# A change to a kernel

A Trainium2 kernel in raw Bass. Each change is traced through the code before it is run; then its result is given, and at the end why.

## The inputs

From the reference program:

~~~python
D_MODEL = 1024
BATCH = 1
SEQ = 512
DEPTH = 1
DEC_BATCH = 8
DEC_SEQ = 4
PAST_LEN = 4096
PAGE_SIZE = 128
MIX_WIDTH = D_MODEL
POOL_WIDTH = MIX_WIDTH // 2
POOL_WINDOWS = (2, 4, 8, 16)
POOL_GROUPS = len(POOL_WINDOWS)
POOL_GROUP_DIM = POOL_WIDTH // POOL_GROUPS
POOL_BUF = max(POOL_WINDOWS) - 1
SGU_WIDTH = MIX_WIDTH - POOL_WIDTH
SGU_HEADS = 4
SGU_HEAD_DIM = SGU_WIDTH // SGU_HEADS
CHUNK = 128
IN_WIDTH = POOL_WIDTH + 2 * SGU_WIDTH
N_EXPERTS = 32
TOP_K = 4
D_FF = D_MODEL
SWIGLU_LIMIT = 7.0
SWIGLU_ALPHA = 1.702
MOE_BLOCK = 128
PLE_DIM = 256
RMS_EPS = 1e-6
LN_EPS = 1e-5
kernel_name = "hybrid_pool_sgu_moe_decoder_step"
_drawn_inputs = setup_inputs
def setup_inputs(seed: int = 0) -> dict:
    key = jax.random.key(seed)
    ks = jax.random.split(key, 32)
    f32 = jnp.float32
    nrm = lambda k, shape, scale: jax.random.normal(k, shape, f32) * scale
    return {
        "x_prompt": nrm(ks[0], (BATCH, SEQ, D_MODEL), 1.0),
        "x_sample": nrm(ks[1], (DEC_BATCH, DEC_SEQ, D_MODEL), 1.0),
        "state_pool": nrm(ks[2], (DEPTH, DEC_BATCH, POOL_BUF, POOL_WIDTH), 1.0),
        "p_prompt": nrm(ks[3], (DEPTH, BATCH, SEQ, PLE_DIM), 1.0),
        "p_sample": nrm(ks[4], (DEPTH, DEC_BATCH, DEC_SEQ, PLE_DIM), 1.0),
        "norm_mix": 1.0 + nrm(ks[5], (DEPTH, D_MODEL), 0.01),
        "w_in": nrm(ks[6], (DEPTH, D_MODEL, IN_WIDTH), D_MODEL ** -0.5),
        "w_pool": nrm(ks[7], (DEPTH, POOL_GROUPS, POOL_GROUP_DIM, POOL_GROUP_DIM), POOL_GROUP_DIM ** -0.5),
        "pool_scale": 1.0 + nrm(ks[8], (DEPTH, POOL_GROUPS, POOL_GROUP_DIM), 0.1),
        "sgu_ln_g": 1.0 + nrm(ks[9], (DEPTH, SGU_HEADS, SGU_HEAD_DIM), 0.01),
        "sgu_ln_b": nrm(ks[10], (DEPTH, SGU_HEADS, SGU_HEAD_DIM), 0.01),
        "sgu_w": nrm(ks[11], (DEPTH, SGU_HEADS, CHUNK, CHUNK), CHUNK ** -0.5),
        "sgu_b": 1.0 + nrm(ks[12], (DEPTH, SGU_HEADS, CHUNK), 0.1),
        "w_out": nrm(ks[13], (DEPTH, MIX_WIDTH, D_MODEL), MIX_WIDTH ** -0.5),
        "norm_ffn": 1.0 + nrm(ks[14], (DEPTH, D_MODEL), 0.01),
        "w_router": nrm(ks[15], (DEPTH, D_MODEL, N_EXPERTS), D_MODEL ** -0.5),
        "b_router": nrm(ks[16], (DEPTH, N_EXPERTS), 0.01),
        "w_up": nrm(ks[17], (DEPTH, N_EXPERTS, D_MODEL, 2 * D_FF), D_MODEL ** -0.5),
        "b_up": nrm(ks[18], (DEPTH, N_EXPERTS, 2 * D_FF), 0.01),
        "w_down": nrm(ks[19], (DEPTH, N_EXPERTS, D_FF, D_MODEL), D_FF ** -0.5),
        "b_down": nrm(ks[20], (DEPTH, N_EXPERTS, D_MODEL), 0.01),
        "w_ple_gate": nrm(ks[21], (DEPTH, D_MODEL, D_MODEL), D_MODEL ** -0.5),
        "w_ple_proj": nrm(ks[22], (DEPTH, PLE_DIM, D_MODEL), PLE_DIM ** -0.5),
        "norm_final": 1.0 + nrm(ks[23], (D_MODEL,), 0.01),
    }
def setup_inputs(seed=0):
    import zlib
    import numpy as np
    out = dict(_drawn_inputs(seed))
    spreads = {}
    factors = {'sgu_ln_g': 19.588,
     'sgu_ln_b': 65.024,
     'b_up': 8.0,
     'b_down': 59.875,
     'norm_final': 194.799,
     'norm_mix': 2.748,
     'norm_ffn': 10.959,
     'b_router': 8.0}
    for name, (base, spread) in spreads.items():
        noise = np.random.default_rng([zlib.crc32(name.encode()), seed]).standard_normal(out[name].shape)
        drawn = base * np.exp(spread * noise) if base else spread * noise
        out[name] = __import__('jax').numpy.asarray(drawn.astype(out[name].dtype))
    for name, factor in factors.items():
        out[name] = (out[name] * factor).astype(out[name].dtype)
    return out
~~~

## The kernel

This version passes the check below. Parts that the changes do not touch are left out, as marked.

~~~python
from contextlib import ExitStack
import concourse.bass as bass
from concourse import mybir
F32 = mybir.dt.float32
F32R = mybir.dt.float32r
I32 = mybir.dt.int32
U32 = mybir.dt.uint32
ALU = mybir.AluOpType
ACT = mybir.ActivationFunctionType
AX = mybir.AxisListType
P = 128
RING = 6
SPLIT = 3
# ... lines 14 to 19 left out
def build(nc, x_prompt, x_sample, state_pool, p_prompt, p_sample, norm_mix, w_in, w_pool, pool_scale,
# ... lines 21 to 23 left out
    SEQ, D = x_prompt.shape[1:]
    DB, DS = x_sample.shape[:2]
    NS = DB * DS
    T = SEQ + NS
    TT = SEQ // P + 1
    LAST = TT - 1
    NT = [P] * LAST + [NS]
    PW = state_pool.shape[3]
    PB = state_pool.shape[2]
    G = PW // P
    WINDOWS = (2, 4, 8, 16)
    KD = D // P
    IN = w_in.shape[2]
    SG = (IN - PW) // 2
    E = w_router.shape[2]
    FF = w_down.shape[2]
# ... lines 40 to 44 left out
    LEAD = 16
# ... lines 46 to 54 left out
    with ctx:
        def sb(name, shape, dt=F32, scope=ctx):
            return scope.enter_context(nc.sbuf_tensor(name, shape, dt))
        def sem(name):
            return ctx.enter_context(nc.semaphore(name))
        ident = sb("ident", [P, P])
        resid = sb("resid", [P, TT, D])
# ... lines 62 to 66 left out
        block_expert = sb("block_expert", [P, NBLK])
        block_expert_i = sb("block_expert_i", [P, NBLK], I32)
        over_i = sb("over_i", [P, 1], I32)
        cur_block = sb("cur_block", [P, 1])
# ... lines 71 to 76 stand in the diff
        half_neg = sb("half_neg", [P, 16])
        x_rows = sb("x_rows", [P, D])
        picks = sb("picks", [P, TT, P])
        same_block = sb("same_block", [P, TT, E])
        in_block = sb("in_block", [P, 2, TT, E])
        tok_slot = sb("tok_slot", [P, 2, TT])
        junk_b = sb("junk_b", [P, NBLK])
        rows = sb("rows", [P, 4], U32)
        rows_tmp = sb("rows_tmp", [P, 3], U32)
        token_of = sb("token_of", [P, 1], U32)
# ... lines 87 to 92 stand in the diff
            w_v_sb = sb("w_v_sb", [P, KD, SG], scope=s)
# ... lines 94 to 100 stand in the diff
        x2T_hi = sb("x2T_hi", [P, 2, KD, P], F32R)
        x2T_lo = sb("x2T_lo", [P, 2, KD, P], F32R)
# ... lines 103 to 112 stand in the diff
                v_sb = sb("v_sb", [P, TT, SG], scope=s2)
                sumA = sb("sumA", [P, EXT], scope=s2)
                sumB = sb("sumB", [P, EXT], scope=s2)
                diff = sb("diff", [P, T], scope=s2)
                gated = sb("gated", [P, T], scope=s2)
            w_proj_sb = sb("w_proj_sb", [P, KP, D], scope=s)
            p_sb = sb("p_sb", [P, TT, PD], scope=s)
            pT = sb("pT", [P, KP, T], scope=s)
            chosen_row = sb("chosen_row", [P, TT, TOPK, E], scope=s)
            with ExitStack() as s2:
                w_pool_sb = sb("w_pool_sb", [P, G, P], scope=s2)
                sgu_w_sb = sb("sgu_w_sb", [P, G, P], scope=s2)
                wsT = sb("wsT", [P, G, P], scope=s2)
# ... lines 126 to 158 left out
            before = sb("before", [P, P], scope=s)
# ... lines 160 to 175 left out
        with ExitStack() as s:
            w_hi = sb("w_hi", [P, SPLIT, 2 * FF], F32R, scope=s)
            w_lo = sb("w_lo", [P, SPLIT, 2 * FF], F32R, scope=s)
# ... lines 179 to 188 left out
        with ExitStack() as s:
            gate_lo = sb("gate_lo", [P, KD, D], F32R, scope=s)
            gate = sb("gate", [P, 2, D], scope=s)
            out_rows = sb("out_rows", [P, 2, D], scope=s)
            gain_f = sb("gain_f", [P, D], scope=s)
            sb("aT_and_y_rows", [P, 3, D], scope=s)
            gate_hi = [sb(f"gate_hi{i}", [P, 2, D], F32R, scope=s) for i in range(2)]
            sb("bias_picks", [P, 2, P], scope=s)
            gate_hi += [sb("gate_hi2", [P, 2, D], F32R, scope=s), gate_hi3]
# ... lines 198 to 203 stand in the diff
        ps = ctx.enter_context(nc.psum_tensor("ps", [P, 8, 512], F32))
        START = [("xT", 0), ("v", 0), ("xT", 1), ("xT", 2), ("v", 1), ("xT", 3), ("xT", 4), ("v", 2), ("misc", 0), ("v", 3),
                 ("blockw", 0), ("v", 4)]
        assert TT == 5
        JOBS = [(name, "A" if name[0] in ("xT", "v") else "V") for name in START]
        JOBS += [(("z", g), "A") for g in range(G)] + [(("newpool", 0), "A")]
        for g in range(G):
            JOBS += [(("u", g), "A"), (("pool", g), "V"), (("gating", g), "V")]
        for t in range(TT + 2):
            if t < TT:
                JOBS.append((("out", t), "V"))
            if t == LAST:
                JOBS += [(("pT", i), "A") for i in range(TT)]
# ... lines 217 to 223 left out
        JOB = {name: n for n, (name, _) in enumerate(JOBS)}
        EMPTIED = {}
# ... lines 226 to 228 left out
        s_job = sem("job_filled")
        s_emptied = {"A": sem("job_emptied_act"), "V": sem("job_emptied_dve")}
        def bank(name, b=0):
            return ps[:, 2 * (JOB[name] % 4) + b, :]
        def banks(name):
            n = 2 * (JOB[name] % 4)
            return ps[:, n:n + 2, :]
        def job_free(pe, name):
            n = JOB[name]
            if n >= 4:
                old, who = JOBS[n - 4]
                pe.wait_ge(s_emptied[who], EMPTIED[old])
# ... lines 241 to 247 stand in the diff
        s_resid0 = sem("resid_tail_zeroed")
        s_sq = sem("squares_summed")
        s_var = sem("variances")
# ... lines 251 to 255 left out
        s_wpart = sem("mask_parts")
# ... lines 257 to 260 left out
        s_sum = sem("window_sums")
        s_diff = sem("diffs")
        s_mix = sem("mix_written")
# ... lines 264 to 269 left out
        s_bias = sem("bias_table")
# ... lines 271 to 289 left out
        s_atp = sem("activation_transposed")
        s_ahi = sem("aT_hi_ready")
        s_alo = sem("aT_lo_ready")
# ... lines 293 to 298 stand in the diff
        s_x2h = sem("x2T_hi_ready")
        s_x2l = sem("x2T_lo_ready")
        s_ghi = sem("gate_weights_hi")
# ... lines 302 to 340 left out
        def gate_product(pe, t):
# ... lines 342 to 346 left out
            for b in range(2):
                cols = slice(b * 512, (b + 1) * 512)
# ... lines 349 to 354 left out
            for b in range(2):
                for k in range(KD):
                    mm = pe.matmul(ps[:, 2 * (t % 2) + b, :], x2T_lo[:, t % 2, k, :],
                                   gate_hi[k // 2][:, k % 2, b * 512:(b + 1) * 512], start=False, stop=(k == KD - 1),
                                   skip_group_check=True)
            mm.then_inc(s_gmm, 1)
        block = ctx.enter_context(nc.Block())
        @block.sync
        def _(sp):
            def load(dst, src, name):
                sp.dma_start(dst, src).then_inc(ld[name], 16)
# ... lines 366 to 375 left out
            sp.dma_start(resid[0:NS, LAST, :], x_sample.rearrange("b s d -> (b s) d")).then_inc(s_x[LAST], 16)
            load(sgu_w_sb[:], sgu_w[0].rearrange("h i j -> i h j"), "sgu")
            load(state_sb[0:DB * PB, :], state_pool[0].rearrange("b r c -> (b r) c"), "state")
            load(scale4[:], pool_scale[0], "state")
            load(ln_g[:], sgu_ln_g.rearrange("a h i -> (a h i)").partition_broadcast(P), "ln")
            load(ln_b[:], sgu_ln_b.rearrange("a h i -> (a h i)").partition_broadcast(P), "ln")
            for k in range(0, KD, 4):
                load(w_z_sb[:, k:k + 4, :], w_in_v[:, k:k + 4, 0:PW], "w_z")
            load(w_pool_sb[:], w_pool[0].rearrange("g c d -> c g d"), "pool_w")
            load(sgu_bias[:].rearrange("p h i -> p (h i)"), sgu_b.rearrange("a h i -> (a h i)").partition_broadcast(P), "small")
            load(gain2[:], norm_ffn[0].partition_broadcast(P), "gain2")
            load(w_router_sb[:], w_router[0].rearrange("(k p) e -> p k e", p=P), "router")
            load(b_router_sb[:], b_router, "router")
            for k in range(0, KD, 4):
# ... lines 390 to 399 stand in the diff
                    if STEP_CHUNKS * J + s >= RING:
                        wait_hi(sp, J, s - RING)
                        wait_lo(sp, J, s - RING)
# ... lines 403 to 406 left out
                sp.wait_ge(s_job, JOB[("out", LAST)] + 1)
# ... lines 408 to 425 left out
            sp.wait_ge(s_mix, 2 * G)
# ... lines 427 to 430 left out
            for t in range(TT):
                sp.wait_ge(s_xn, TT + t + 1)
                sp.dma_start(xn_dram[t * P:t * P + NT[t], :], xn[0:NT[t], t % 2, :]).then_inc(s_xrow[t], 16)
# ... lines 434 to 456 left out
            sp.dma_start(gain_f[:], norm_final.partition_broadcast(P)).then_inc(ld["gain_f"], 16)
            sp.wait_ge(s_scat, 16 * n_over + 16 * E)
            y4 = y4_dram.rearrange("(t k) d -> t (k d)", k=TOPK)
            for t in range(TT):
# ... lines 461 to 465 left out
                for h in range(2):
                    sp.dma_start(raw[0:NT[t], i + h, :], y4[t * P:t * P + NT[t], h * 2 * D:(h + 1) * 2 * D]).then_inc(s_yk[t % YB][h], 16)
            for t in range(TT):
                sp.wait_ge(s_orow, t + 1)
                dst = y_prompt[0, t * P:(t + 1) * P, :] if t < LAST else y_sample.rearrange("b s d -> (b s) d")
                sp.dma_start(dst, out_rows[0:NT[t], t % 2, :]).then_inc(s_ost[t % 2], 16)
# ... lines 472 to 475 left out
        def _(pool):
            chain = [0]
            def link(ins):
                chain[0] += 1
# ... lines 480 to 486 stand in the diff
                               pattern=[[-1, P]], channel_multiplier=1).then_inc(s_ident, 1)
            pool.wait_ge(s_const, 1)
            for t in range(TT):
                pool.wait_ge(s_var, t + 1)
                pool.tensor_tensor(rstd1[:, t:t + 1], var1[:, t:t + 1], half_neg[:, 0:1], ALU.pow).then_inc(s_rstd, 1)
            pool.wait_ge(ld["sgu"], 16)
            pool.affine_select(out=sgu_w_sb[:], in_=sgu_w_sb[:], compare_op=ALU.is_ge, fill=0.0, base=0,
                               pattern=[[0, G], [-1, P]], channel_multiplier=1).then_inc(s_wpart, 1)
            link(pool.memset(same_seq[:], 1.0))
            link(pool.affine_select(out=same_seq[:], in_=same_seq[:], compare_op=ALU.is_ge, fill=0.0, base=0,
# ... lines 497 to 505 stand in the diff
                           allow_small_or_imprecise_dtypes=True))
            for g, w in enumerate(WINDOWS):
# ... lines 508 to 533 left out
            for g in range(G):
                job_emptied = EMPTIED[("z", g)]
                pool.wait_ge(s_emptied["A"], job_emptied)
                pool.wait_ge(s_emptied["V"], EMPTIED[("misc", 0)])
                src = ext[:, g, :]
                if g >= 1:
                    pool.wait_ge(s_diff, g)
                for i in range(g + 1):
# ... lines 542 to 544 left out
                    ins = pool.tensor_tensor(dst[:, lo:EXT], src[:, lo:EXT], src[:, lo - sh:EXT - sh], ALU.add)
                    if i < g:
                        link(ins)
# ... lines 548 to 553 stand in the diff
                pool.tensor_tensor(rstd2[:, t:t + 1], var2[:, t:t + 1], half_neg[:, 0:1], ALU.pow).then_inc(s_rstd, 1)
            last_token = pool.to_reg(T - 1)
            last_row = pool.to_reg(T * TOPK - 1)
            def gather(u):
                found, used = (u + 1, u) if isinstance(u, int) else (pool.to_reg(u + 1), pool.to_reg(u))
                pool.wait_ge(s_xzero, 1)
# ... lines 560 to 564 left out
                pool.indirect_dma_start(x_rows[:], None, xn_dram[:, :],
# ... lines 566 to 574 left out
            def lo_part(J, s):
                wait_split_used(pool, s_lused, J, s)
                wait_hi(pool, J, s)
                pool.tensor_tensor(w_lo[:, s % SPLIT, :], raw[:, s % RING, :], w_hi[:, s % SPLIT, :].bitcast(F32),
                                   ALU.subtract).then_inc(s_lo["P"], 1)
# ... lines 580 to 612 left out
            for t in range(TT):
                pool.wait_ge(s_var3, t + 1)
                pool.tensor_tensor(rstd3[:, t:t + 1], var3[:, t:t + 1], half_neg[:, 0:1], ALU.pow).then_inc(s_rstd3, 1)
        @block.scalar
        def _(act):
            act.dma_start(gain[:], norm_mix[0].partition_broadcast(P)).then_inc(ld["gain"], 16)
# ... lines 619 to 626 left out
            for what, t in START:
                if what == "xT":
                    job_filled(act, ("xT", t))
                    act.activation(xT[:, :, t * P:(t + 1) * P],
                                   banks(("xT", t)).rearrange("p a (b n) -> p (a b) n", n=P),
                                   ACT.Copy).then_inc(s_emptied["A"], 1)
                    for ts in {0: (1, 2, 3), 1: (4,)}.get(t, ()):
                        square1(ts)
# ... lines 635 to 647 stand in the diff
            job_filled(act, ("newpool", 0))
            act.activation(pool_rows[0:PB, :], bank(("newpool", 0))[0:PB, :], ACT.Copy).then_inc(s_achain, 1)
            act.activation(pool_rows_s[0:NS, :], bank(("newpool", 0), 1)[0:NS, :], ACT.Copy).then_inc(s_emptied["A"], 1)
            act.wait_ge(s_achain, 1)
            act.dma_start(new_pool_prompt[0, 0], pool_rows[0:PB, :]).then_inc(s_out, 16)
            act.wait_ge(s_emptied["A"], EMPTIED[("newpool", 0)])
            for b in range(DB):
                act.dma_start(new_pool_sample[0, b, PB - DS:PB, :], pool_rows_s[b * DS:(b + 1) * DS, :]).then_inc(s_out, 16)
# ... lines 656 to 663 stand in the diff
            act.wait_ge(s_out, 16 * STORES)
            for i in range(2):
                act.dma_start(bias_raw[i * E:(i + 1) * E, 0:2 * FF], b_up[0]).then_inc(ld["bias"], 16)
                act.dma_start(bias_raw[i * E:(i + 1) * E, 2 * FF:], b_down[0]).then_inc(ld["bias"], 16)
            def square2(t):
                act.wait_ge(s_emptied["V"], EMPTIED[("out", t)])
                act.wait_ge(s_sq, TT + t)
                act.activation(junk[:], resid[:, t, :], ACT.Square, accum_out=sq2[:, t:t + 1]).then_inc(s_sq, 1)
            def bias_high():
                act.wait_ge(ld["bias"], 64)
                act.activation(bias_hl[0:2 * E, :], bias_raw[0:2 * E, :], ACT.Copy).then_inc(s_bias_hi, 1)
            def p_transposed(t):
                job_filled(act, ("pT", t))
                n = NT[t]
                act.activation(pT[:, :, t * P:t * P + n],
                               bank(("pT", t))[:, 0:KP * P].rearrange("p (k n) -> p k n", n=P)[:, :, 0:n],
                               ACT.Copy).then_inc(s_emptied["A"], 1)
            def ple_out(t):
                job_filled(act, ("ple", t))
                act.activation(ple[0:NT[t], t, :], banks(("ple", t))[0:NT[t]].rearrange("p a n -> p (a n)"),
                               ACT.Copy).then_inc(s_emptied["A"], 1)
            square2(0)
            for t in range(TT):
# ... lines 687 to 693 left out
                if t == LAST:
                    act.wait_ge(s_bias, 2)
                    ple_out(0)
                if t >= 2:
                    act.wait_ge(s_job, JOB[("logits", t - 2)] + 1)
                job_filled(act, ("h2T", t))
                act.activation(h2T[:, t % 2, :, :], banks(("h2T", t)).rearrange("p a (b n) -> p (a b) n", n=P),
                               ACT.Copy).then_inc(s_emptied["A"], 1)
            ple_out(1)
            def hi_part(J, s):
# ... lines 704 to 707 left out
                act.activation(w_hi[:, s % SPLIT, :], raw[:, s % RING, :], ACT.Copy).then_inc(s_hi, 1)
            for t in range(TT):
                act.wait_ge(s_xrow[t], 16)
            act.wait_ge(s_job, JOB[("logits", LAST)] + 1)
# ... lines 712 to 719 left out
            def xT_high(u):
                act.wait_ge(s_xtp, u + 1)
                act.activation(xT_hi[:].rearrange("p k n -> p (k n)"), tp, ACT.Copy).then_inc(s_xhi, 1)
            def aT_high(u):
                act.wait_ge(s_atp, u + 1)
                act.activation(aT_hi[:].rearrange("p k n -> p (k n)"), tp, ACT.Copy).then_inc(s_ahi, 1)
# ... lines 726 to 728 left out
            def y_out(u, chunks):
# ... lines 730 to 732 left out
                act.activation(y_rows[:], dn, ACT.Copy).then_inc(s_y, 1)
# ... lines 734 to 762 left out
            def gate_high(c):
                wait_landed(act, J, STEP_CHUNKS + c)
                act.activation(gate_hi[c][:].rearrange("p j n -> p (j n)"), raw[:, c, :], ACT.Copy).then_inc(s_ghi, 1)
# ... lines 766 to 778 left out
            for t in range(TT):
# ... lines 780 to 782 left out
                act.activation(x2T_hi[:, t % 2, :, :].rearrange("p k n -> p (k n)"), ps[:, 4 + 2 * (t % 2):6 + 2 * (t % 2), :].rearrange("p a n -> p (a n)"),
                               ACT.Copy).then_inc(s_x2h, 1)
# ... lines 785 to 788 left out
        def _(pe):
            pe.wait_ge(s_ident, 1)
            def transposes(name, src):
                job_free(pe, name)
                for k in range(KD):
                    mm = pe.transpose(bank(name, k // 4)[:, (k % 4) * P:(k % 4 + 1) * P], src[:, k * P:(k + 1) * P], ident[:])
                mm.then_inc(s_job, 1)
            def project_v(t):
                name = ("v", t)
                job_free(pe, name)
                pe.wait_ge(s_emptied["A"], EMPTIED[("xT", t)])
                pe.wait_ge(ld["w_v"], 32)
                for k in range(KD):
                    mm = pe.matmul(bank(name), xT[:, k, t * P:(t + 1) * P], w_v_sb[:, k, :], start=(k == 0), stop=(k == KD - 1))
                mm.then_inc(s_job, 1)
            def misc():
                name = ("misc", 0)
                job_free(pe, name)
                pe.wait_ge(s_wpart, 1)
                pe.wait_ge(ld["state"], 32)
# ... lines 809 to 813 left out
                pe.transpose(bank(name, 1)[:, G * n:G * n + G], scale4[:], ident[0:G, 0:G]).then_inc(s_job, 1)
            def block_weights():
# ... lines 816 to 818 left out
                pe.wait_ge(s_emptied["V"], EMPTIED[("misc", 0)])
                for h in range(G):
                    mm = pe.matmul(bank(name)[0:NS, h * DS:(h + 1) * DS], rep[0:DS, :], wsT[0:DS, h, 0:DS], start=True, stop=True)
                mm.then_inc(s_job, 1)
            for what, t in START:
                if what == "xT":
                    pe.wait_ge(s_xn, t + 1)
                    transposes(("xT", t), xn[:, t % 2, :])
                elif what == "v":
                    project_v(t)
                elif what == "misc":
# ... lines 830 to 845 stand in the diff
            for g in range(G):
                pe.transpose(bank(name)[0:PB, g * P:(g + 1) * P], ext[:, g, LEAD + SEQ - PB:LEAD + SEQ], ident[:])
# ... lines 848 to 857 stand in the diff
                pe.matmul(bank(name), w_pool_sb[:, g, :], diff[:, 0:SEQ], start=True, stop=True)
                pe.matmul(bank(name, 1)[:, 0:NS], w_pool_sb[:, g, :], diff[:, SEQ:T], start=True, stop=True).then_inc(s_job, 1)
                name = ("gating", g)
                job_free(pe, name)
                pe.wait_ge(s_v, TT)
                pe.wait_ge(s_emptied["V"], EMPTIED[("blockw", 0)])
                for t in range(LAST):
                    pe.matmul(bank(name)[:, t * P:(t + 1) * P], v_sb[:, t, g * P:(g + 1) * P], wsT[:, g, :], start=True, stop=True)
# ... lines 866 to 872 stand in the diff
                name = ("ple", t)
                n = NT[t]
                job_free(pe, name)
                pe.wait_ge(s_emptied["A"], EMPTIED[("pT", t)])
                for b in range(2):
                    for k in range(KP):
                        mm = pe.matmul(bank(name, b)[0:n, :], pT[:, k, t * P:t * P + n], w_proj_sb[:, k, b * 512:(b + 1) * 512],
                                       start=(k == 0), stop=(k == KP - 1))
                mm.then_inc(s_job, 1)
            for i in range(TT + 2):
                if i < TT:
# ... lines 884 to 896 stand in the diff
                    pe.wait_ge(ld["p"], 32)
                    for t in range(TT):
                        name = ("pT", t)
                        n = NT[t]
                        job_free(pe, name)
                        for k in range(KP):
                            mm = pe.transpose(bank(name)[:, k * P:k * P + n], p_sb[0:n, t, k * P:(k + 1) * P], ident[0:n, 0:n])
                        mm.then_inc(s_job, 1)
# ... lines 905 to 909 left out
                if 0 <= i - 2 < TT:
# ... lines 911 to 913 left out
                    pe.wait_ge(s_emptied["A"], EMPTIED[("h2T", t)])
                    pe.matmul(bank(name)[:, 0:E], ones[0:1, :], b_router_sb[:], start=True, stop=False)
                    for k in range(KD):
                        mm = pe.matmul(bank(name)[:, 0:E], h2T[:, t % 2, k, :], w_router_sb[:, k, :], start=False, stop=(k == KD - 1))
                    mm.then_inc(s_job, 1)
# ... lines 919 to 927 left out
            for t in range(TT):
                mm = pe.matmul(bank(name, 1)[:, 0:E], ones[:], mask[:, t, :], start=(t == 0), stop=(t == LAST))
            mm.then_inc(s_job, 1)
# ... lines 931 to 934 left out
            for t in range(TT):
                mm = pe.matmul(bank(name)[:, 0:1], picks[:, t, :], tok_slot[:, 1, t:t + 1], start=(t == 0), stop=(t == LAST))
            mm.then_inc(s_job, 1)
            for t in range(3, TT):
                embedding(t)
            pe.wait_ge(s_emptied["A"], TOTAL["A"])
            pe.wait_ge(s_emptied["V"], TOTAL["V"])
            def slots(u):
# ... lines 943 to 946 left out
                for t in range(TT):
                    mm = pe.matmul(slot_sum, picks[:, t, :], tok_slot[:, 1, t:t + 1], start=(t == 0), stop=(t == LAST))
                mm.then_inc(s_rowps, 1)
            def x_transposes(u):
# ... lines 951 to 955 left out
                for k in range(KD):
                    mm = pe.transpose(tp[:, k * P:(k + 1) * P], x_rows[:, k * P:(k + 1) * P], ident[:])
                mm.then_inc(s_xtp, 1)
            def a_transposes(u):
                pe.wait_ge(s_act, u + 1)
                pe.wait_ge(s_xlo, u + 2)
                for k in range(KD):
                    mm = pe.transpose(tp[:, k * P:(k + 1) * P], lin[:, k * P:(k + 1) * P], ident[:])
                mm.then_inc(s_atp, 1)
            def bias(out, oh, lo, hi):
                for c in range(lo, hi, 512):
                    pe.matmul(out[:, c - lo:c - lo + 512], oh[:], bias_hl[:, c:c + 512], start=True, stop=False,
                              skip_group_check=True)
            def hi_products(J, s, out, parts):
                wait_hi(pe, J, s)
                for xs in (0, 1):
                    for xh, xl, base, width in parts:
                        for c in range(0, width, 512):
                            mm = pe.matmul(out[:, c:c + 512], (xh, xl)[xs], w_hi[:, s % SPLIT, base + c:base + c + 512],
                                           start=False, stop=False, skip_group_check=True)
                mm.then_inc(s_hused, 1)
            def lo_products(J, s, out, parts, last):
                wait_lo(pe, J, s)
                for k, (xh, xl, base, width) in enumerate(parts):
                    for c in range(0, width, 512):
                        mm = pe.matmul(out[:, c:c + 512], xh, w_lo[:, s % SPLIT, base + c:base + c + 512],
                                       start=False, stop=last and k == len(parts) - 1, skip_group_check=True)
                mm.then_inc(s_lused, 1)
# ... lines 984 to 1032 left out
            pe.wait_ge(s_bias, 2)
# ... lines 1034 to 1062 left out
            for t in range(TT):
# ... lines 1064 to 1066 left out
                for k in range(KD):
                    mm = pe.transpose(ps[:, 4 + 2 * (t % 2) + k // 4, (k % 4) * P:(k % 4 + 1) * P],
                                      resid[:, t, k * P:(k + 1) * P], ident[:])
                mm.then_inc(s_x2tp, 1)
# ... lines 1071 to 1074 left out
        def _(dve):
# ... lines 1076 to 1083 left out
            dve.wait_ge(ld["gain"], 16)
            for t in range(TT):
                dve.wait_ge(s_sq, t + 1)
                dve.tensor_scalar(var1[:, t:t + 1], sq1[:, t:t + 1], 1.0 / D, NORM_EPS, ALU.mult, ALU.add).then_inc(s_var, 1)
# ... lines 1088 to 1092 left out
            def layernorm_stats(t):
                n = NT[t]
                dve.wait_ge(s_emptied["A"], EMPTIED[("v", t)])
                for h in range(G):
                    ins = dve.bn_stats(stats[0:n, h, :], v_sb[0:n, t, h * P:(h + 1) * P])
                link(ins)
                for h in range(G):
                    ins = dve.bn_aggr(mean_var[0:n, t, h, :], stats[0:n, h, :])
                link(ins)
                dve.tensor_scalar(ln_var[0:n, t, :], mean_var[0:n, t, :, 1], LN_EPS, None, ALU.add).then_inc(s_lnv, 1)
            def difference(g):
                w = 1.0 / WINDOWS[g]
                dve.wait_ge(s_sum, g + 1)
# ... lines 1106 to 1110 left out
                def new(a):
                    return a.rearrange("p (b s) -> p b s", b=DB)[:, :, LEAD:]
                dve.scalar_tensor_tensor(out=diff[:, SEQ:T].rearrange("p (b s) -> p b s", b=DB),
                                         in0=new(sumA[:, LEAD + SEQ:]), scalar=w, in1=new(ext[:, g, LEAD + SEQ:]),
                                         op0=ALU.mult, op1=ALU.subtract).then_inc(s_diff, 1)
            def pool_out(g):
                name = ("pool", g)
                job_filled(dve, name)
                dve.tensor_scalar(ext[:, g, LEAD:LEAD + SEQ], bank(name), scaleT[:, g:g + 1], None, ALU.mult).then_inc(s_mix, 1)
                dve.tensor_scalar(ext[:, g, LEAD + SEQ:LEAD + T], bank(name, 1)[:, 0:NS], scaleT[:, g:g + 1], None,
                                  ALU.mult).then_inc(s_emptied["V"], 1)
            def layernorm_apply(t):
                n = NT[t]
                dve.wait_ge(s_lnr, t + 1)
                for h in range(G):
                    v = v_sb[0:n, t, h * P:(h + 1) * P]
                    ins = dve.tensor_scalar(v, v, mean_var[0:n, t, h, 0:1], ln_rstd[0:n, t, h:h + 1], ALU.subtract, ALU.mult)
                link(ins)
                v = v_sb[0:n, t, :]
                link(dve.tensor_tensor(v, v, ln_g[0:n, :], ALU.mult))
                dve.tensor_tensor(v, v, ln_b[0:n, :], ALU.add).then_inc(s_v, 1)
            def gating_out(g):
                name = ("gating", g)
                job_filled(dve, name)
                if g >= 1:
                    dve.wait_ge(s_mix, 2 * g)
# ... lines 1137 to 1139 left out
                dve.tensor_tensor(gated[:, SEQ:].rearrange("p (b s) -> p b s", b=DB),
                                  bank(name, 1)[:, 0:NS].rearrange("p (b s) -> p b s", b=DB),
                                  sgu_bias[:, g:g + 1, 0:DS].to_broadcast([P, DB, DS]), ALU.add).then_inc(s_emptied["V"], 1)
                dve.wait_ge(s_emptied["V"], EMPTIED[name])
                dve.wait_ge(s_emptied["A"], EMPTIED[("u", g)])
                dve.tensor_tensor(uT[:, g, :], gated[:], uT[:, g, :], ALU.mult).then_inc(s_mix, 1)
# ... lines 1146 to 1153 left out
            dve.tensor_copy(scaleT[:], bank(name, 1)[:, G * n:G * n + G]).then_inc(s_emptied["V"], 1)
            name = ("blockw", 0)
            job_filled(dve, name)
            dve.wait_ge(s_wpart, 2)
            for h in range(G):
                few = bank(name)[0:NS, h * DS:(h + 1) * DS].rearrange("p (o s) -> p o s", o=1).to_broadcast([NS, DB, DS])
                ins = dve.tensor_tensor(block_w[0:NS, h, :].rearrange("p (b s) -> p b s", b=DB), few, same_seq[0:NS], ALU.mult)
            ins.then_inc(s_emptied["V"], 1)
            dve.wait_ge(s_const, 1 + G)
            link(dve.reciprocal(head_fix[:], head_fix[:]))
            for g, w in enumerate(WINDOWS):
# ... lines 1165 to 1175 stand in the diff
                pool_out(g)
                if g < G - 1:
                    difference(g + 1)
                gating_out(g)
            def logits_top(t):
                name = ("logits", t)
                job_filled(dve, name)
                dve.tensor_copy(logits[:, t, :], bank(name)[:, 0:E]).then_inc(s_emptied["V"], 1)
                dve.wait_ge(s_emptied["V"], EMPTIED[name])
# ... lines 1185 to 1194 left out
            dve.wait_ge(ld["gain2"], 16)
            dve.wait_ge(s_const, 14)
            for i in range(TT + 2):
                if i < TT:
# ... lines 1199 to 1203 left out
                    ins.then_inc(s_emptied["V"], 1)
                if 0 <= i - 2 < TT:
                    logits_top(i - 2)
                if i < TT:
                    dve.wait_ge(s_sq, TT + i + 1)
                    dve.tensor_scalar(var2[:, i:i + 1], sq2[:, i:i + 1], 1.0 / D, NORM_EPS, ALU.mult, ALU.add).then_inc(s_var, 1)
# ... lines 1210 to 1215 left out
                if i == 2:
                    dve.wait_ge(s_bias_hi, 1)
                    dve.tensor_tensor(bias_hl[E:2 * E, :], bias_raw[E:2 * E, :], bias_hl[E:2 * E, :].bitcast(F32),
                                      ALU.subtract).then_inc(s_bias, 1)
            def lo_part(J, s):
                wait_split_used(dve, s_lused, J, s)
                wait_hi(dve, J, s)
                dve.tensor_tensor(w_lo[:, s % SPLIT, :], raw[:, s % RING, :], w_hi[:, s % SPLIT, :].bitcast(F32),
                                  ALU.subtract).then_inc(s_lo["V"], 1)
# ... lines 1225 to 1234 left out
            dve.tensor_copy(rank[:].rearrange("p t e -> p (t e)"), bank(name)[:, 0:TT * E]).then_inc(s_emptied["V"], 1)
            dve.wait_ge(s_emptied["V"], EMPTIED[name])
# ... lines 1237 to 1253 left out
            dve.tensor_scalar(rows[:, 0:1], bank(("slots", 0))[:, 0:1], float(NO_ROW), None, ALU.add).then_inc(s_emptied["V"], 1)
            dve.wait_ge(s_emptied["V"], EMPTIED[("slots", 0)])
# ... lines 1256 to 1297 left out
            def xT_low(u):
                dve.wait_ge(s_xhi, u + 1)
                dve.tensor_tensor(xT_lo[:].rearrange("p k n -> p (k n)"), tp, xT_hi[:].rearrange("p k n -> p (k n)").bitcast(F32),
                                  ALU.subtract).then_inc(s_xlo, 1)
            def aT_low(u):
                dve.wait_ge(s_ahi, u + 1)
                dve.tensor_tensor(aT_lo[:].rearrange("p k n -> p (k n)"), tp, aT_hi[:].rearrange("p k n -> p (k n)").bitcast(F32),
                                  ALU.subtract).then_inc(s_alo, 1)
# ... lines 1306 to 1309 left out
            def activation(u):
                dve.wait_ge(s_gs, u + 1)
                dve.wait_ge(s_lin, u + 1)
                dve.scalar_tensor_tensor(out=lin[:], in0=lin[:], scalar=1.0, in1=sig[:], op0=ALU.add,
                                         op1=ALU.mult).then_inc(s_act, 1)
            def step(J, first=False):
                moe["n"] = 0
                for x in range(STEP_CHUNKS):
# ... lines 1318 to 1324 stand in the diff
                        lo_part(J, s)
                    if x == 4:
                        aT_low(J)
# ... lines 1328 to 1333 left out
                xT_low(J + 2)
                assert moe["n"] == LINKS
# ... lines 1336 to 1344 left out
            next_expert(0)
            dve.wait_ge(s_exp, TT)
            mlink(dve.reciprocal(exp_rcp[:], exp_sum[:]))
# ... lines 1348 to 1357 stand in the diff
                if s == 3:
                    row_numbers(1)
            clamps(0, UP_CHUNKS)
            bias_picks(1)
            xT_low(1)
# ... lines 1363 to 1384 left out
            for c in range(DN_CHUNKS):
                dve.wait_ge(s_ghi, c + 1)
                dve.tensor_tensor(gate_lo[:, 2 * c:2 * c + 2, :].rearrange("p j n -> p (j n)"), raw[:, c, :],
                                  gate_hi[c][:].rearrange("p j n -> p (j n)").bitcast(F32), ALU.subtract).then_inc(s_glo, 1)
            dve.wait_ge(ld["gain_f"], 16)
# ... lines 1390 to 1407 left out
            def finish(t):
# ... lines 1409 to 1415 left out
                dve.tensor_scalar(var3[:, t:t + 1], sq3[:, t:t + 1], 1.0 / D, NORM_EPS, ALU.mult, ALU.add).then_inc(s_var3, 1)
# ... lines 1417 to 1421 left out
            def x2_low(t):
                dve.wait_ge(s_x2h, t + 1)
                dve.tensor_tensor(x2T_lo[:, t % 2].rearrange("p k n -> p (k n)"),
                                  ps[:, 4 + 2 * (t % 2):6 + 2 * (t % 2), :].rearrange("p a n -> p (a n)"),
                                  x2T_hi[:, t % 2].rearrange("p k n -> p (k n)").bitcast(F32), ALU.subtract).then_inc(s_x2l, 1)
# ... lines 1427 to 1455 left out
~~~

## The check

Each version is built for the chip and then run in the instruction-level simulator with its race detector on. The run must end, and the outputs must be finite and agree with the reference within bounds. A version can fail by a data race, a semaphore race, a deadlock, NaN or inf, wrong values, a read of memory that it has not written, or a refusal by the build. The simulator fills memory that was never written with NaN and refuses most reads of bytes that still belong to an earlier tile.

## Change 1, to the kernel above

~~~diff
--- before.py
+++ after.py
@@ -71,6 +71,8 @@
         cur_expert = sb("cur_expert", [P, 1])
         bias_row = sb("bias_row", [P, 1])
         with ExitStack() as s:
+            xTh = sb("xTh", [P, KD, T], F32R, scope=s)
+        with ExitStack() as s:
             bias_hl = sb("bias_hl", [P, 2 * FF + D], F32R, scope=s)
         gate_hi3 = sb("gate_hi3", [P, 2, D], F32R)
         junk_t = sb("junk_t", [P, D])
@@ -87,6 +89,8 @@
         with ExitStack() as s:
             xT = sb("xT", [P, KD, TT * P], scope=s)
         with ExitStack() as s:
+            xTl = sb("xTl", [P, KD, TT * P], F32R, scope=s)
+        with ExitStack() as s:
             bias_raw = sb("bias_raw", [P, 2 * FF + D], scope=s)
         ple = sb("ple", [P, TT, D])
         with ExitStack() as s:
@@ -94,7 +98,12 @@
             w_z_sb = sb("w_z_sb", [P, KD, PW], scope=s)
             w_u_sb = sb("w_u_sb", [P, KD, SG], scope=s)
         with ExitStack() as s:
-            w_out_sb = [sb(f"w_out_sb{i}", [P, KD // 2, D], scope=s) for i in range(2)]
+            w_u_hi = sb("w_u_hi", [P, KD, SG], F32R, scope=s)
+            w_z_lo = sb("w_z_lo", [P, KD, PW], F32R, scope=s)
+            w_u_lo = sb("w_u_lo", [P, KD, SG], F32R, scope=s)
+        with ExitStack() as s:
+            w_out_b = sb("w_out_b", [P, KD // 2, D], scope=s)
+            w_out_a = sb("w_out_a", [P, KD // 2, D], scope=s)
         with ExitStack() as s:
             raw = sb("raw", [P, RING, 2 * FF], scope=s)
         sb("raw_0_1", [P, 2, 2 * FF])
@@ -103,10 +112,14 @@
         sb("raw_4_5", [P, 2, 2 * FF])
         with ExitStack() as s:
             ext = sb("ext", [P, G, EXT], scope=s)
+            with ExitStack() as s2:
+                w_z_hi1 = sb("w_z_hi1", [P, KD // 2, PW], F32R, scope=s2)
             uT = sb("uT", [P, G, T], scope=s)
             gain = sb("gain", [P, D], scope=s)
             gain2 = sb("gain2", [P, D], scope=s)
             xn = sb("xn", [P, 2, D], scope=s)
+            with ExitStack() as s2:
+                w_z_hi0 = sb("w_z_hi0", [P, KD // 2, PW], F32R, scope=s2)
             h2T = sb("h2T", [P, 2, KD, P], scope=s)
             junk = sb("junk", [P, D], scope=s)
             with ExitStack() as s2:
@@ -198,6 +211,10 @@
             sq3 = sb("sq3", [P, TT], scope=s)
             var3 = sb("var3", [P, TT], scope=s)
             rstd3 = sb("rstd3", [P, TT], scope=s)
+        w_z_hi = (w_z_hi0, w_z_hi1)
+        w_z_halves = [slice(i * KD // 2, (i + 1) * KD // 2) for i in range(2)]
+        HT = T // 2
+        assert SEQ > HT
         STORES = 3 + DB
         YB = 2
         YK_SLOT = (4, 0)
@@ -241,7 +258,7 @@
         def job_filled(eng, name):
             eng.wait_ge(s_job, JOB[name] + 1)
         ld = {n: sem("ld_" + n) for n in (
-            "gain w_v w_z w_u small pool_w state sgu ln w_out gain2 router bias ple p gain_f w_out2".split())}
+            "gain w_v w_z w_u small pool_w state sgu ln w_out gain2 router bias ple p gain_f w_out2 w_out3".split())}
         s_x = [sem(f"ld_x_{t}") for t in range(TT)]
         s_ident = sem("ident_made")
         s_const = sem("constants_made")
@@ -293,6 +310,12 @@
         s_y = sem("y_rows_ready")
         s_scat = sem("y_rows_stored")
         s_xzero = sem("x_rows_zeroed")
+        s_xh = sem("xT_high_parts")
+        s_xl = sem("xT_low_parts")
+        s_wzh = sem("w_z_high_parts")
+        s_wzl = sem("w_z_low_parts")
+        s_wuh = sem("w_u_high_part")
+        s_wul = sem("w_u_low_part")
         s_yk = [[sem(f"expert_rows_landed_{i}_{h}") for h in range(2)] for i in range(YB)]
         s_comb = sem("moe_added")
         s_x2tp = sem("x2_transposed")
@@ -390,10 +413,11 @@
                 load(w_u_sb[:, k:k + 4, :], w_in_v[:, k:k + 4, PW:PW + SG], "w_u")
             sp.dma_start(new_pool_sample[0, :, 0:PB - DS, :], state_pool[0, :, DS:PB, :]).then_inc(s_out, 16)
             w_out_v = w_out.rearrange("a (i k p) n -> p (a i) k n", p=P, k=KD // 2)
-            sp.wait_ge(s_job, JOB[("v", LAST)] + 1)
-            load(w_out_sb[0][:], w_out_v[:, 0], "w_out")
             sp.wait_ge(s_job, JOB[("z", G - 1)] + 1)
-            load(w_out_sb[1][:], w_out_v[:, 1], "w_out2")
+            load(w_out_a[:], w_out_v[:, 0], "w_out")
+            sp.wait_ge(s_job, JOB[("u", G - 1)] + 1)
+            load(w_out_b[:, 0:KD // 4, :], w_out_v[:, 1, 0:KD // 4, :], "w_out2")
+            load(w_out_b[:, KD // 4:, :], w_out_v[:, 1, KD // 4:, :], "w_out3")
             def raw_free(J, s):
                 if isinstance(J, int):
                     sp.wait_ge(s_job, JOB[("u", G - 1) if s in (RING - 2, RING - 1) else ("out", LAST)] + 1)
@@ -480,7 +504,6 @@
                 ins.then_inc(s_pchain, 1)
                 pool.wait_ge(s_pchain, chain[0])
             pool.memset(resid[:, LAST, :], 0.0).then_inc(s_resid0, 1)
-            pool.memset(x_rows[:], 0.0).then_inc(s_xzero, 1)
             pool.memset(half_neg[:], -0.5).then_inc(s_const, 1)
             link(pool.memset(ident[:], 0.0))
             pool.affine_select(out=ident[:], in_=ident[:], compare_op=ALU.not_equal, fill=1.0, base=0,
@@ -497,9 +520,6 @@
                                     pattern=[[-DS, DB], [0, DS]], channel_multiplier=1))
             pool.affine_select(out=same_seq[:], in_=same_seq[:], compare_op=ALU.is_ge, fill=0.0, base=DS - 1,
                                pattern=[[DS, DB], [0, DS]], channel_multiplier=-1).then_inc(s_wpart, 1)
-            pool.wait_ge(s_wpart, 2)
-            pool.memset(bias_hl[2 * E:P, :].bitcast(F32), 0.0).then_inc(s_bias, 1)
-            pool.wait_ge(s_bias, 1)
             pool.memset(ext[:, :, 0:LEAD], 0.0).then_inc(s_ext0, 1)
             pool.memset(ext[:, :, LEAD + SEQ:], 0.0).then_inc(s_ext0, 1)
             link(pool.iota(pos_iota[:], pattern=[[1, LEAD]], base=1, channel_multiplier=0,
@@ -548,6 +568,12 @@
                     else:
                         ins.then_inc(s_sum, 1)
                     src = dst
+            pool.wait_ge(s_job, JOB[("u", G - 1)] + 1)
+            pool.memset(x_rows[:], 0.0).then_inc(s_xzero, 1)
+            pool.wait_ge(s_xzero, 1)
+            pool.wait_ge(s_sum, G)
+            pool.memset(bias_hl[2 * E:P, :].bitcast(F32), 0.0).then_inc(s_bias, 1)
+            pool.wait_ge(s_bias, 1)
             pool.wait_ge(s_sum, G)
             for t in range(TT):
                 pool.wait_ge(s_var, TT + t + 1)
@@ -635,13 +661,23 @@
                 elif what == "v":
                     job_filled(act, ("v", t))
                     act.activation(v_sb[0:NT[t], t, :], bank(("v", t))[0:NT[t], :], ACT.Gelu).then_inc(s_emptied["A"], 1)
+                if (what, t) == ("xT", LAST):
+                    act.wait_ge(ld["w_z"], 32)
+                    for i, ks in enumerate(w_z_halves):
+                        act.activation(w_z_hi[i][:], w_z_sb[:, ks, :], ACT.Copy).then_inc(s_wzh, 1)
+                    for i in range(TT):
+                        act.wait_ge(s_emptied["A"], EMPTIED[("xT", i)])
+                        act.activation(xTh[:, :, i * P:i * P + NT[i]], xT[:, :, i * P:i * P + NT[i]], ACT.Copy).then_inc(s_xh, 1)
+            act.wait_ge(ld["w_u"], 32)
+            act.activation(w_u_hi[:], w_u_sb[:], ACT.Copy).then_inc(s_wuh, 1)
             act.wait_ge(s_ext0, 2)
             act.wait_ge(s_emptied["V"], EMPTIED[("misc", 0)])
             for g in range(G):
                 name = ("z", g)
                 job_filled(act, name)
-                new = bank(name, 1)[:, 0:NS]
-                act.activation(ext[:, g, LEAD:LEAD + SEQ], bank(name), ACT.Copy)
+                new = bank(name, 1)[:, SEQ - HT:HT]
+                act.activation(ext[:, g, LEAD:LEAD + HT], bank(name)[:, 0:HT], ACT.Copy)
+                act.activation(ext[:, g, LEAD + HT:LEAD + SEQ], bank(name, 1)[:, 0:SEQ - HT], ACT.Copy)
                 act.activation(new_cols[:, g, :], new, ACT.Copy)
                 act.activation(ext[:, g, LEAD + SEQ:].rearrange("p (b s) -> p b s", b=DB)[:, :, LEAD:],
                                new.rearrange("p (b s) -> p b s", b=DB), ACT.Copy).then_inc(s_emptied["A"], 1)
@@ -656,8 +692,8 @@
             for g in range(G):
                 name = ("u", g)
                 job_filled(act, name)
-                act.activation(uT[:, g, 0:SEQ], bank(name), ACT.Gelu)
-                act.activation(uT[:, g, SEQ:], bank(name, 1)[:, 0:NS], ACT.Gelu).then_inc(s_emptied["A"], 1)
+                act.activation(uT[:, g, :].rearrange("p (b n) -> p b n", b=2), banks(name)[:, :, 0:HT],
+                               ACT.Gelu).then_inc(s_emptied["A"], 1)
             act.wait_ge(s_v, TT)
             act.dma_start(new_sgu_v.rearrange("a b s c -> (a b s) c"), v_sb[0:NS, LAST, :]).then_inc(s_out, 16)
             act.wait_ge(s_mix, 2 * G)
@@ -830,16 +866,29 @@
                     misc()
                 else:
                     block_weights()
-            def project(name, w, g):
+            def project(name, w_hi_of, w_lo, g, x_low):
                 job_free(pe, name)
+                cols = slice(g * P, (g + 1) * P)
                 for k in range(KD):
-                    wk = w[:, k, g * P:(g + 1) * P]
-                    pe.matmul(bank(name), wk, xT[:, k, 0:SEQ], start=(k == 0), stop=(k == KD - 1))
-                    mm = pe.matmul(bank(name, 1)[:, 0:NS], wk, xT[:, k, SEQ:T], start=(k == 0), stop=(k == KD - 1))
+                    for b in range(2):
+                        half = slice(b * HT, (b + 1) * HT)
+                        pe.matmul(bank(name, b)[:, 0:HT], w_hi_of(k)[:, cols], xTh[:, k, half], start=(k == 0), stop=False,
+                                  skip_group_check=True)
+                        pe.matmul(bank(name, b)[:, 0:HT], w_lo[:, k, cols], xTh[:, k, half], start=False, stop=False,
+                                  skip_group_check=True)
+                for k in range(KD):
+                    if x_low:
+                        pe.wait_ge(s_xl, k + 1)
+                    for b in range(2):
+                        half = slice(b * HT, (b + 1) * HT)
+                        mm = pe.matmul(bank(name, b)[:, 0:HT], w_hi_of(k)[:, cols], xTl[:, k, half], start=False,
+                                       stop=(k == KD - 1), skip_group_check=True)
                 mm.then_inc(s_job, 1)
-            pe.wait_ge(ld["w_z"], 32)
+            pe.wait_ge(s_wzh, 2)
+            pe.wait_ge(s_wzl, 2)
+            pe.wait_ge(s_xh, TT)
             for g in range(G):
-                project(("z", g), w_z_sb, g)
+                project(("z", g), lambda k: w_z_hi[k // (KD // 2)][:, k % (KD // 2)], w_z_lo, g, x_low=(g == 0))
             name = ("newpool", 0)
             job_free(pe, name)
             pe.wait_ge(s_emptied["A"], EMPTIED[("z", G - 1)])
@@ -848,10 +897,11 @@
             for g in range(G):
                 mm = pe.transpose(bank(name, 1)[0:NS, g * P:(g + 1) * P], new_cols[:, g, :], ident[:])
             mm.then_inc(s_job, 1)
-            pe.wait_ge(ld["w_u"], 32)
+            pe.wait_ge(s_wuh, 1)
+            pe.wait_ge(s_wul, 1)
             pe.wait_ge(ld["pool_w"], 16)
             for g in range(G):
-                project(("u", g), w_u_sb, g)
+                project(("u", g), lambda k: w_u_hi[:, k], w_u_lo, g, x_low=False)
                 name = ("pool", g)
                 job_free(pe, name)
                 pe.wait_ge(s_diff, g + 1)
@@ -866,7 +916,6 @@
                 pe.matmul(bank(name, 1)[:, 0:NS], v_sb[0:NS, LAST, g * P:(g + 1) * P], block_w[0:NS, g, :],
                           start=True, stop=True).then_inc(s_job, 1)
             pe.wait_ge(ld["w_out"], 16)
-            pe.wait_ge(ld["w_out2"], 16)
             pe.wait_ge(ld["router"], 32)
             pe.wait_ge(s_const, 14)
             def embedding(t):
@@ -884,13 +933,19 @@
                     name = ("out", i)
                     n = NT[i]
                     job_free(pe, name)
-                    for b in range(2):
-                        for k in range(KD):
-                            if i == 0 and b == 0:
-                                pe.wait_ge(s_mix, 2 * G - 1 if k < KD - 1 else 2 * G)
-                            rows_k = ext[:, k, LEAD + i * P:LEAD + i * P + n] if k < G else uT[:, k - G, i * P:i * P + n]
-                            mm = pe.matmul(bank(name, b)[0:n, :], rows_k, w_out_sb[k // (KD // 2)][:, k % (KD // 2), b * 512:(b + 1) * 512],
-                                           start=(k == 0), stop=(k == KD - 1))
+                    for ks in w_z_halves:
+                        for b in range(2):
+                            for k in range(ks.start, ks.stop):
+                                if i == 0 and b == 0:
+                                    pe.wait_ge(s_mix, 2 * G - 1 if k < KD - 1 else 2 * G)
+                                    if k == KD // 2:
+                                        pe.wait_ge(ld["w_out2"], 16)
+                                    if k == 3 * KD // 4:
+                                        pe.wait_ge(ld["w_out3"], 16)
+                                rows_k = ext[:, k, LEAD + i * P:LEAD + i * P + n] if k < G else uT[:, k - G, i * P:i * P + n]
+                                w = (w_out_a, w_out_b)[k // (KD // 2)][:, k % (KD // 2), b * 512:(b + 1) * 512]
+                                mm = pe.matmul(bank(name, b)[0:n, :], rows_k, w, start=(k == 0), stop=(k == KD - 1),
+                                               skip_group_check=True)
                     mm.then_inc(s_job, 1)
                 if i == LAST:
                     pe.wait_ge(ld["ple"], 16)
@@ -1165,11 +1220,24 @@
                 ins = dve.tensor_scalar(head_fix[:, g, :], head_fix[:, g, :], float(w), None, ALU.mult)
             link(ins)
             dve.wait_ge(ld["ln"], 32)
-            for i in range(TT + 1):
-                if i < TT:
-                    layernorm_stats(i)
-                if i >= 1:
-                    layernorm_apply(i - 1)
+            layernorm_stats(0)
+            for i, ks in enumerate(w_z_halves):
+                dve.wait_ge(s_wzh, i + 1)
+                dve.tensor_tensor(w_z_lo[:, ks, :], w_z_sb[:, ks, :], w_z_hi[i][:].bitcast(F32), ALU.subtract).then_inc(s_wzl, 1)
+            layernorm_apply(0)
+            for t in (1, 2):
+                layernorm_stats(t)
+                layernorm_apply(t)
+            job_filled(dve, ("v", LAST))
+            dve.wait_ge(s_xh, TT)
+            for k in range(KD):
+                dve.tensor_tensor(xTl[:, k, 0:T], xT[:, k, 0:T], xTh[:, k, :].bitcast(F32), ALU.subtract).then_inc(s_xl, 1)
+            layernorm_stats(3)
+            layernorm_apply(3)
+            dve.wait_ge(s_wuh, 1)
+            dve.tensor_tensor(w_u_lo[:], w_u_sb[:], w_u_hi[:].bitcast(F32), ALU.subtract).then_inc(s_wul, 1)
+            layernorm_stats(4)
+            layernorm_apply(4)
             dve.wait_ge(ld["small"], 16)
             difference(0)
             for g in range(G):
@@ -1318,7 +1386,7 @@
                     s = UP_CHUNKS + x
                     if x == 1 and first:
                         activation(0)
-                    if x == 1:
+                    if x == 2:
                         find(J + 2)
                         next_expert(J + 2)
                     if lo_by(s) == "V":
@@ -1348,10 +1416,10 @@
             dve.tensor_tensor(topw[:], exps[:], exp_rcp[:].rearrange("p (t o) -> p t o", o=1).to_broadcast([P, TT, TOPK]), ALU.mult)
             bias_picks(0)
             lo_part(0, 1)
+            xT_low(0)
             lo_part(0, 2)
             find(1)
             next_expert(1)
-            xT_low(0)
             for s in range(3, UP_CHUNKS):
                 if lo_by(s) == "V":
                     lo_part(0, s)
~~~

### Trace

1. Hunks in order.
 - xTh [P,8,544] F32R gets a scope of its own in front of bias_hl's.
 - xTl [P,8,640] gets a scope after xT's.
 - w_u_hi, w_z_lo and w_u_lo form a scope after the w_v/w_z/w_u one; w_out_b and w_out_a follow.
 - w_z_hi1 lies before uT, w_z_hi0 before h2T. HT = 272.
 - Semaphores s_xh, s_xl, s_wzh, s_wzl, s_wuh, s_wul and ld w_out3 are new.
 - The w_out loads are re-gated. The x_rows and bias_hl memsets move behind job u(3).
 - ACT makes the high parts and copies z and u from 272-column halves. PE projects in three products. DVE makes the low parts. find and xT_low move.

2. In-place low parts. Does xTl destroy xT while it is needed? xT's scope closes before xTl's opens, so both start at one address with one row pitch (640). `dve.tensor_tensor(xTl[:, k, 0:T], xT[:, k, 0:T], ...)` writes each element over its own source. Other readers of xT are project_v and ACT's xTh copies. `job_filled(dve, ("v", LAST))` and `dve.wait_ge(s_xh, TT)` cover both, so the overlay is ordered.

3. The weight overlay. w_v, w_z and w_u take 16384 B each. w_u_hi takes w_v's bytes, w_z_lo those of w_z, w_u_lo those of w_u. ACT writes w_u_hi after the START loop, which contains job_filled v(4), the last reader of w_v. DVE waits s_wzh i+1 before each w_z half and s_wuh 1 before w_u. w_out_b lies on w_u_hi and is loaded after u(3). w_out_a lies on w_z_lo and is loaded after z(3). Each overlay has its wait.

4. w_z_hi. w_z_hi1 takes 8192 B of uT's 8704. uT is first written after job u(0), which PE issues after z(3). w_z_hi0 takes h2T's 8192 B, written after the logits phase begins. The read after z is finished, so these are ordered as well.

5. PSUM for z(0): each half is 272 fp32 in a bank of 512. Each bank gets start=True only at k=0, b=its own, so one first_mm clears each bank and all later products add. The new tokens are global columns 512..543, in half 1 at 240..271; `bank(name, 1)[:, SEQ - HT:HT]` is 240:272. For u, two runs of 272 fill uT's 544. Shapes agree. x_low waits s_xl 1..8 for g=0 only; later groups follow on the same PE stream. Operands are F32R on both sides.

6. Deadlock? ACT, after xT(4), waits for w_z loads and its own s_emptied, both satisfiable. DVE: stats(0) needs v(0); w_z_lo needs s_wzh 1 and 2 from ACT; v(4), job 11, needs v(2), job 7, emptied by ACT, which comes after the xTh loop. That loop waits on nothing from DVE. stats(3) and s_wuh follow. Pool's new wait for u(3) sits after its window sums and before rstd2; u(3) needs no later Pool work: PE's pool(g) needs s_diff, which needs s_sum, issued earlier. No cycle shows.

7. s_bias. Pool increments once and waits 1. DVE's increment is at i == 2, after outputs that need rstd2, which Pool makes after that wait. The order stays, and ACT's `s_bias, 2` needs both.

8. Output projection. With i=0, b=0, k=4 waits w_out2 and k=6 waits w_out3, each 16. b=1 for k 4..7 comes after b=0's on PE. The loads split w_out_b at KD//4 = 2, i.e. k=6. Correct.

9. Now xTh's extent. It needs 8*544*4 = 17408 B from the base after bias_row. bias_hl needs 3072*4 = 12288 B from the same base. After both scopes close, the permanent tensors start at that base: gate_hi3 8192 B (0..8192), junk_t 4096 B (8192..12288), then `half_neg = sb("half_neg", [P, 16])` at 12288..12352, x_rows at 12352..16448, picks from 16448. So xTh covers half_neg, x_rows and 960 B of picks, where bias_hl ended exactly before half_neg. The diff moves the memsets of x_rows and bias_hl, but `pool.memset(half_neg[:], -0.5)` stays at the start and is not repeated.

10. Which write hits it? Byte 12288 is element 3072 = 5*544 + 352: k=5, columns 352..367, in token tile 2 (256..383). ACT's `act.activation(xTh[:, :, i * P:i * P + NT[i]], ...)` with i=2 replaces all 16 columns of -0.5 by normalized activations. Conversely, does anything later write half_neg and damage xTh? Its only memset is before, so xTh itself stays whole.

11. Who reads half_neg afterwards? rstd1: those reads precede xn, the transposes and hence xT(4), so they are ordered before the clobber. rstd2: `pool.tensor_tensor(rstd2[:, t:t + 1], var2[:, t:t + 1], half_neg[:, 0:1], ALU.pow)` comes after the wait for u(3), so it certainly reads xTh's element and raises var2 to an arbitrary power. rstd3 does the same. The values are finite but wrong.

12. Is any read unordered against ACT's i=2 write? ln_rstd is made between s_lnv and s_lnr; its lines are among the ones left out. DVE forms `ln_var = var + LN_EPS` and waits s_lnr, the pattern of the other pow steps on Pool, and four heads per tile would use columns 0:4 of the 16-wide half_neg. ACT waits for neither s_lnr nor anything from Pool between xT(4) and the xTh copies. DVE makes stats for tiles 0, 1 and 2 without waiting for s_xh, so such reads for tiles 0..2 and the write at i=2 have no order either way. That is a race over half_neg, earlier than rstd2. It rests on an unseen line, though a strongly implied one.

13. The remaining x_rows and picks bytes: x_rows is zeroed after u(3), the last reader of xTh; picks belongs to routing, later still. The find and xT_low moves touch MoE order only, with some lines unseen.

14. Weighing: the overlap of xTh with half_neg is certain, and wrong rstd2 is certain on every schedule if the run gets that far. The layernorm powers meet the same bytes earlier with no ordering, and the race detector should stop there first. Forecast is a data race on half_neg, wrong values the alternative.

Verdict before the run: it fails with a data race (chance of passing: 4 in 100).

### Result

The version read memory that it had not written, or went out of bounds.

~~~text
RuntimeError: Attempt to read data for sbuf tensor half_neg (id: 23) accessed memory that's potentially conflicting with
  - xTh (line 57, 
~~~

## Trying a fix

Step 9 found it: the message, cut after "line 57,", refuses a read of `half_neg`, whose bytes 12288..12352 `xTh` overlays. The constant needs bytes outside `xTh`; declaring it before that scope supplies them, whereas refilling would leave step 12's likely layernorm reads unordered. Other overlaid tensors are written later.

~~~diff
--- before.py
+++ after.py
@@ -71,4 +71,5 @@
         cur_expert = sb("cur_expert", [P, 1])
         bias_row = sb("bias_row", [P, 1])
+        half_neg = sb("half_neg", [P, 16])
         with ExitStack() as s:
             xTh = sb("xTh", [P, KD, T], F32R, scope=s)
@@ -77,5 +78,4 @@
         gate_hi3 = sb("gate_hi3", [P, 2, D], F32R)
         junk_t = sb("junk_t", [P, D])
-        half_neg = sb("half_neg", [P, 16])
         x_rows = sb("x_rows", [P, D])
         picks = sb("picks", [P, TT, P])
~~~

With `half_neg` ahead of `xTh`, every power on Pool reads bytes that no overlay covers. `bias_hl`, `gate_hi3` and `junk_t` move 64 B together, `x_rows` keeps its address, and the space total stays. `xTh` now reaches 1024 B into `picks`, which routing fills after u(3). What remains is a fault hidden behind the first, in the moved `find` and `xT_low` calls or in left-out lines; a pass is the likelier outcome. Chance of passing: 80 in 100.

The patched version passed the check.

The run confirms that `half_neg` outside `xTh` ends the refusal and that nothing else fails; the patched version was not run on a chip. The patch cures the fault, adds no wait and gives up no part of the change. "Other overlaid tensors are written later" follows from printed lines for `x_rows`, `bias_hl` and `gate_hi3`; for `junk_t` and `picks` it guesses at left-out lines. No printed line asks for another repair.

## Why change 1 failed

The deciding rule is in the stated check: the simulator refuses most reads of bytes that still belong to an earlier tile. Before the change `bias_hl`, 12288 B from the same base, ended exactly where `half_neg` began, so nothing wrote over the constant. A chip would be harmed too, by the code's addresses: `var2` would be raised to an activation value instead of -0.5 (not run).

The trace in hindsight. Steps 9 and 10 reached the overlap with correct arithmetic. The naming of its first symptom went wrong, in steps 11 and 14. Step 11 concluded "The values are finite but wrong", and step 14 that "the race detector should stop there first". Both left out the printed rule on bytes of an earlier tile. The `rstd2` read, after ACT's write, is such a read on every schedule, so a comparison of values could not come first.

Step 12's race rests on an assumed operand; the refusal is certain if the run gets that far. The forecast should therefore have been a refused read. Step 12 also goes too far for tile 2: `layernorm_stats(2)` waits until ACT has emptied `("v", 2)`, which ACT does after its `xTh` copies, so a pow for that tile comes after the write at i = 2. Only tiles 0 and 1 lack such an order. The run reported no race, and in the patched version no scoped tensor that is printed covers `half_neg`.

"Finite" in step 11 was also unproved. Step 4 dates the first write of `h2T` loosely: it comes with the `("h2T", t)` jobs, before the logits that read it, and still after the last z product.

To carry over. When a larger tensor is put in a closed scope, add up the tensors that reuse its bytes and find any that is written before it and read after it, with no write of its own in between. Under this check most such reads are refused as another tensor's data, before any wrong value can be compared.
